# A change to a kernel

A Trainium2 kernel in raw Bass. Each change is traced through the code before it is run; then its result is given, and at the end why.

## The inputs

From the reference program:

~~~python
D_MODEL = 1024
BATCH = 1
SEQ = 256
DEPTH = 4
N_MIXERS = 3
EXPAND = 2
D_INNER = EXPAND * D_MODEL
CONF_KERNEL = 31
SHORT_KERNEL = 3
FOX_HEADS = 16
FOX_HEAD_DIM = D_INNER // FOX_HEADS
Q_BLOCK = 128
NORM_EPS = 1e-6
N_A = (DEPTH + 2) // 3
N_B = (DEPTH + 1) // 3
N_C = DEPTH // 3
DEPTH_2 = 1
HEAD_DIM = 64
REL_BUCKETS = 32
REL_MAX_DIST = 2048
A_HEADS = 8
A_IDX_HEADS = 4
A_IDX_DIM = 64
A_TOPK_MAX = 256
B_HEADS = 8
B_KV_HEADS = 2
B_GROUP = B_HEADS // B_KV_HEADS
B_CMP_LEN = 32
B_CMP_STRIDE = 16
B_SEL_LEN = 64
B_SEL_TOPK_MAX = 16
B_WINDOW = 512
B_Q_BLOCK = 64
C_GROUPS = ((128, 1), (512, 4), (2048, 16))
C_HEADS_PER_GROUP = 4
C_HEADS = C_HEADS_PER_GROUP * len(C_GROUPS)
C_PAD = 2048
REL_HEADS = A_HEADS + B_HEADS + C_HEADS
D_FF = ((8 * D_MODEL + 3 * 256 - 1) // (3 * 256)) * 256
IN_TOTAL = sum(IN_SIZES)
_gather_rows = jax.vmap(lambda a, i: a[i])
_drawn_inputs = setup_inputs
def setup_inputs(seed=0):
    out = dict(first_inputs(seed))
    for name, value in second_inputs(seed + 1).items():
        if name != "x":
            out[name + "_2"] = value
    return out
def setup_inputs(seed=0):
    import zlib
    import numpy as np
    out = dict(_drawn_inputs(seed))
    spreads = {}
    factors = {'a_conv_b': 3.17,
     'a_ln_b': 5.69,
     'b_q_norm': 3.242,
     'b_k_norm': 3.532,
     'qk_norm_g_2': 2.785}
    for name, (base, spread) in spreads.items():
        noise = np.random.default_rng([zlib.crc32(name.encode()), seed]).standard_normal(out[name].shape)
        drawn = base * np.exp(spread * noise) if base else spread * noise
        out[name] = jnp.asarray(drawn.astype(out[name].dtype))
    for name, factor in factors.items():
        out[name] = (out[name] * factor).astype(out[name].dtype)
    return out
~~~

## The kernel

This version passes the check below. Parts that the changes do not touch are left out, as marked.

~~~python
from contextlib import ExitStack
import numpy as np
import concourse.bass as bass
from concourse import mybir
F32 = mybir.dt.float32
F32R = mybir.dt.float32r
ALU = mybir.AluOpType
ACT = mybir.ActivationFunctionType
AX = mybir.AxisListType.X
P = 128
S = 256
TB = S // P
# ... lines 13 to 24 left out
HD = 64
# ... lines 26 to 51 left out
def constants():
# ... lines 53 to 61 left out
    for tb in range(TB):
# ... lines 63 to 78 left out
def program(nc, t, out):
    ctx = ExitStack()
    with ctx:
# ... lines 82 to 88 left out
        def sem(name):
            return ctx.enter_context(nc.semaphore(name))
# ... lines 91 to 114 left out
        vb_flat = sb("vb", TB * E)
        vb = vb_flat[:, :].rearrange("p (b n) -> p b n", b=TB)
# ... lines 117 to 138 left out
        xnat = yb[:, 0:8, :].rearrange("p k t -> p (k t)").rearrange("p (b d) -> p b d", b=TB)
# ... lines 140 to 147 left out
        bank = [ctx.enter_context(nc.psum_tensor(f"bank{i}", [P, 512], F32)) for i in range(8)]
# ... lines 149 to 161 left out
        gate_s = small[:, 16:16 + TB * 24].rearrange("p (b n) -> p b n", b=TB)
# ... lines 163 to 181 left out
        set_done = sem("set_done")
# ... lines 183 to 185 left out
        set_dve = sem("set_dve")
# ... lines 187 to 199 left out
        out_stored = sem("out_stored")
# ... lines 201 to 283 left out
        def hi_to(act, h_last):
            while hi_at[0] <= min(h_last, len(halves) - 1):
# ... lines 286 to 294 left out
                nc.scalar.copy(piece(whi, h)[:, :, 0:n], src).then_inc(hi_done, 1)
# ... lines 296 to 354 left out
        def evicted(kind, h):
            return (f_ev, 2 * FOX_PAIRS.index((kind, h // 4)) + 2)
# ... lines 357 to 442 left out
        def raw_low(dve, ph, g):
            for k in (2 * g, 2 * g + 1):
                dve.wait_ge(rh_done, KD * RAW.index(ph) + k + 1)
# ... lines 446 to 449 left out
        def gain_copy(act):
            act.wait_ge(set_done, 5)
            nc.scalar.copy(cols[:, 0:16], bank[4][:, 0:16]).then_inc(rows_copied, 1)
        def early_rows_copy(act):
            act.wait_ge(set_done, 6)
            nc.scalar.copy(cols[:, 88:184], bank[5][:, 0:96]).then_inc(rows_copied, 1)
            act.wait_ge(set_done, 7)
            nc.scalar.copy(convw[:, 0:496], bank[6][:, 0:496]).then_inc(rows_copied, 1)
        def late_rows_copy(act):
            act.wait_ge(set_done, 8)
            nc.scalar.copy(cols[:, 16:88], bank[6][:, 16:88])
            nc.scalar.copy(cols[:, 184:232], bank[6][:, 184:232]).then_inc(rows_copied, 1)
            act.wait_ge(set_done, 9)
            nc.scalar.copy(convw[:, 496:992], bank[3][:, 0:496]).then_inc(rows_copied, 1)
# ... lines 464 to 467 left out
        def tables_copy(act, vs):
            for v in vs:
                act.wait_ge(tab_done, v + 1)
                nc.scalar.copy(tabs[0:TABLES[v][1], v, :], bank[(2, 7)[v % 2]][0:TABLES[v][1], 0:TABLE]).then_inc(tab_copied, 1)
        def early_rows(pe):
            pe.wait_ge(early_rows_loaded, 16 * 7)
            nc.tensor.transpose(bank[5][:, 0:96], rows[0:96, 1, :], ident[0:96, 0:96]).then_inc(set_done, 1)
            for i in range(4):
                mm = nc.tensor.transpose(bank[6][:, 124 * i:124 * i + 124], rows[0:124, 3 + i, :], ident[0:124, 0:124])
            mm.then_inc(set_done, 1)
        def late_rows(pe):
# ... lines 479 to 481 left out
            nc.tensor.transpose(bank[6][:, 184:232], rows[0:48, 2, :], ident[0:48, 0:48]).then_inc(set_done, 1)
            for i in range(4):
                mm = nc.tensor.transpose(bank[3][:, 124 * i:124 * i + 124], rows[0:124, 7 + i, :], ident[0:124, 0:124])
            mm.then_inc(set_done, 1)
# ... lines 486 to 519 left out
        def norm_high(act, ph, g, u):
# ... lines 521 to 527 left out
            nc.scalar.copy(xh[:, 2 * g:2 * g + 2, :], sqb[:, 2 * g:2 * g + 2, :]).then_inc(xh_done, 1)
        def norm_low(dve, ph, g):
            dve.wait_ge(xh_done, 4 * RESPLIT.index(ph) + g + 1)
# ... lines 531 to 554 left out
        def proj_raw(pe, g, u, ph, opens=False, ends=False):
            b = f_bank if g is None else take_bank(pe, g)
            for a, h in enumerate(hs(u)):
# ... lines 558 to 560 left out
                for k in range(KD):
                    if opens and a == 0:
                        pe.wait_ge(rl_done, KD * RAW.index(ph) + k + 1)
# ... lines 564 to 578 left out
        def proj_T(pe, g, u, first=False, ph=0, at=None):
            b = at if at is not None else take_bank(pe, g)
            for a, h in enumerate(hs(u)):
# ... lines 582 to 587 left out
                for k in range(KD):
                    if first and a == 0 and is_split(h):
                        pe.wait_ge(xn_done, 4 * RESPLIT.index(ph) + k // 2 + 1)
# ... lines 591 to 599 left out
        def proj_N(pe, g, u):
# ... lines 601 to 603 left out
            for tb in range(TB):
# ... lines 605 to 706 left out
        def y_high(act, m, dst):
            act.wait_ge(y_raw, m + 1)
            nc.scalar.copy(dst, yr[:, m % 3, :]).then_inc(y_hid, 1)
        def y_low(dve, m, hi, dst):
            dve.wait_ge(y_hid, m + 1)
            nc.vector.tensor_tensor(dst, yr[:, m % 3, :], hi.bitcast(F32), ALU.subtract).then_inc(y_split, 1)
# ... lines 713 to 1060 left out
        def tr_pe(pe, A, j):
            for i, part in enumerate(A.jobs[j]["parts"]):
# ... lines 1063 to 1066 left out
                if part.get("cmp"):
                    for tb in range(TB):
# ... lines 1069 to 1073 left out
        def pt_act(act, A, j):
            for i, part in enumerate(A.jobs[j]["parts"]):
# ... lines 1076 to 1079 left out
                nc.scalar.copy(PT[0:rows_, p % 6, 0:w], bank[4 + p % 2][0:rows_, 0:w]).then_inc(A.pt_copied, 1)
# ... lines 1081 to 1107 left out
        c_cols = small[:, 176:176 + TB * FH]
# ... lines 1109 to 1136 left out
        def fox_act(act, n):
# ... lines 1138 to 1152 left out
            def high(stage):
                act.wait_ge(f_rr, stage + 1)
                nc.scalar.copy(rr_hl[stage][0:FH, :], rr[0:FH, :]).then_inc(f_hi, 1)
            for G in range(4):
                for i, u in enumerate(n["qk"][G]):
# ... lines 1158 to 1167 left out
                    if (G, i) == (1, 1):
                        act.wait_ge(f_ct, 1)
                        nc.scalar.copy(c_cols, bank[6][:, 0:TB * FH]).then_inc(f_cols, 1)
# ... lines 1171 to 1184 left out
            def evict(j):
# ... lines 1186 to 1189 left out
                for b in range(2):
# ... lines 1191 to 1193 left out
                    else:
                        nc.scalar.copy(vb[:, b, i * 4 * P:(i + 1) * 4 * P], bank[b][:, :]).then_inc(f_ev, 1)
# ... lines 1196 to 1214 left out
        def fox_dve(dve, n):
# ... lines 1216 to 1237 left out
            for G in range(4):
# ... lines 1239 to 1260 left out
                for b in range(4):
                    tile_ready(dve, n, G, b)
                    h = G // 2 * 8 + 2 * b
                    src, dst = bank[b][:, :].rearrange("p (r t) -> p r t", t=S), qk[:, h:h + 2, G % 2, :]
                    if G == 0:
                        nc.vector.tensor_tensor(dst, src, rr_both(), ALU.mult).then_inc(f_raw, 1)
                    else:
                        nc.vector.tensor_copy(dst, src).then_inc(f_raw, 1)
# ... lines 1269 to 1294 left out
        def fox_pe(pe, n):
# ... lines 1296 to 1330 left out
            def v_half(k0, h):
                split_ready(pe, h)
                wh, wl = piece(whi, h), piece(wlo, h)
                for kk in range(2):
                    k = k0 + kk
                    for tb in range(TB):
# ... lines 1337 to 1357 left out
            for G in range(4):
                for k in range(KD):
# ... lines 1360 to 1363 left out
                    if (G, k) == (1, 0):
                        pe.wait_ge(f_c, 4)
                        for tb in range(TB):
# ... lines 1367 to 1407 left out
        def cmp_weights(act, i):
            w0 = t["nsa_cmp_w_2"][0]
            dst = cwv if i == 2 else cwk[:, :, i * HD:(i + 1) * HD]
            act.dma_start(dst, w0[i // 2].rearrange("(l q) d e -> (q d) l e", q=2)).then_inc(cmpw_loaded, 16)
        def short_act(act, n):
            rms_act(act, n["ph"])
            for c in range(KE):
# ... lines 1415 to 1419 left out
                if c >= 2:
                    group_done(act, u)
                    wait(act, c_cu, c - 1)
                    nc.scalar.copy(ccg[:, c % 2, :], bank[g % 2][:, S:2 * S]).then_inc(c_cg, 1)
# ... lines 1424 to 1498 left out
        vflat = vb_flat[:, 0:TB * 1116].rearrange("p (b n) -> p b n", b=TB)
        rest = vb_flat[:, TB * 1116:TB * E]
# ... lines 1501 to 1564 left out
        def mix_copy(act, n, f):
# ... lines 1566 to 1568 left out
            nc.scalar.copy(mixt(2 * f), bank[g % 2][:, :].rearrange("p (a t) -> p a t", t=S)).then_inc(m_mix, 1)
        def o_high(act, j):
            ts = HI_AT.get(j, ())
            if ts:
                act.wait_ge(AM.o_done, ts[-1] + 1)
                y0 = Y_AT[ts[0]]
                nc.scalar.copy(y_hi[:, y0:y0 + len(ts), :], oT[:, ts[0]:ts[-1] + 1, :]).then_inc(oh_done, 1)
        def o_low(dve, j):
            ts = LO_AT.get(j, ())
            if ts:
                dve.wait_ge(oh_done, list(LO_AT).index(j) + 1)
# ... lines 1580 to 1590 left out
        def mixers_act(act, n):
            rms_act(act, n["ph"])
            def spread_rows():
                for at, qs in ((sel_early, EARLY), (sel_late, LATE)):
                    pairs = ident[0:32, 2 * qs[0]:2 * qs[-1] + 2].unsqueeze(2).to_broadcast((32, 2 * len(qs), HD))
                    nc.scalar.copy(at.rearrange("p (g e) -> p g e", e=HD), pairs).then_inc(m_hi, 1)
# ... lines 1597 to 1608 left out
            for i, (kind, g, u) in enumerate(n["in"]):
# ... lines 1610 to 1619 left out
                if kind == "raw":
# ... lines 1621 to 1627 left out
                    elif i >= 4:
                        nc.scalar.copy(slot, b[:, :]).then_inc(m_raw, 1)
                elif kind == "keys":
                    src = b[:, :].rearrange("p (a t) -> p a t", t=S)
                    for g2 in range(B_G):
                        for half in range(2):
                            ins = nc.scalar.copy(qk[64 * half:64 * half + 64, KS:KW + 1, g2, :], src[64 * g2:64 * g2 + 64, :, :])
# ... lines 1635 to 1638 left out
                elif kind == "nat":
                    wn = units[u][0]
                    src = b[:, :].rearrange("p (b n) -> p b n", b=TB)[:, :, 0:wn]
                    nc.scalar.copy(vflat[:, :, NAT_AT[i]:NAT_AT[i] + wn], src).then_inc(m_raw, 1)
                else:
                    src = b[:, :].rearrange("p (a t) -> p a t", t=S)
                    for q in range(2):
                        for g2 in range(B_G):
                            rows_ = slice(64 * g2, 64 * g2 + 64)
                            nc.scalar.copy(cmp_in[q][0:64, g2, :], src[rows_, q, :])
                            ins = nc.scalar.copy(cmp_in[q][64:P, g2, 0:S - 1], src[rows_, q, 1:S])
# ... lines 1650 to 1655 left out
                if i == 8:
                    act.wait_ge(k_mm, 1)
                    nc.scalar.copy(kraw, bank[4][:, 0:30]).then_inc(k_c, 1)
                    nc.scalar.activation(ksq, bank[4][:, 0:30], ACT.Square).then_inc(k_c, 1)
                    act.wait_ge(k_mm, 2)
                    nc.scalar.copy(vcT[0:64, :], bank[5][0:64, 0:30]).then_inc(k_v, 1)
# ... lines 1662 to 1670 left out
                if i == 16:
                    act.wait_ge(m_rr, 1)
                    nc.scalar.copy(mrr_hi, rr[0:32, :]).then_inc(m_hi, 1)
                if i == 10:
                    for g2 in range(2):
                        act.wait_ge(k_mm, 5)
                        nc.scalar.copy(vcN[:, g2, :], bank[5][0:NCMP, 64 + 64 * g2:128 + 64 * g2]).then_inc(k_v, 1)
# ... lines 1678 to 1707 left out
        def mix_high(act, d2):
            act.wait_ge(mixed, d2 + 1)
            nc.scalar.copy(m_hl[:, 2 * d2:2 * d2 + 2, :], mixt(2 * (8 + d2))).then_inc(mh_done, 1)
# ... lines 1711 to 1714 left out
        def mixers_dve(dve, n):
# ... lines 1716 to 1761 left out
            for tb in range(TB):
# ... lines 1763 to 1768 left out
            for r in range(TOPK // 8):
                for tb in range(TB):
# ... lines 1771 to 1775 left out
                for tb in range(TB):
# ... lines 1777 to 1782 left out
            for tb in range(TB):
# ... lines 1784 to 1917 left out
                    spreads(NU + 2 * f + a)
            def branch(p):
                h, c, ends, tiles = n["br"][p]
                b = br_bank(p)
                if p < 2:
                    pe.wait_ge(AM.ttr_done, 2 * NP)
                elif p < 4:
                    pe.wait_ge(m_mix, 12)
                elif p < 6:
                    pe.wait_ge(AM.pt_copied, NP)
                elif p < 8:
                    pe.wait_ge(AM.o_done, p + 3)
                else:
                    pe.wait_ge(br_used, p - 7)
                pe.wait_ge(ol_done, (1, 3, 7)[p // 4])
                split_ready(pe, h)
                wh, wl = piece(whi, h), piece(wlo, h)
                for a in range(2):
                    cs = slice(c + a * P, c + (a + 1) * P)
                    mm = products(b[:, a * S:(a + 1) * S], [((wh[:, k, cs], wl[:, k, cs]), (y_hi[:, y, :], h_lo[:, l, :]))
                                                            for k, (y, l) in enumerate(tiles)])
                if ends:
                    mm.then_inc(half_done, 1)
            for j in range(NJ + 2):
                if j < NJ:
                    qk_pe(pe, AM, j)
                    for f, a in filler_at(j):
                        mix_half(pe, n, f, a)
                else:
                    branch(j - NJ)
                if 1 <= j <= NJ:
                    tr_pe(pe, AM, j - 1)
                if j >= 2:
                    pv_pe(pe, AM, j - 2)
            for p in range(2, 12):
                branch(p)
            out_pe(pe, n, m_hl, m_hl[:, KD:2 * KD, :], KD, ml_done)
        def ffn_act(act, n):
            rms_act(act, n["ph"])
            for i, (g, u) in enumerate(n["gu"]):
                if i == 2:
                    for r in range(4):
                        norm_high(act, n["ph"], r, u)
                act_ahead(act, u)
                src = bank[g % 2]
                if i < 3:
                    raw_wait(act, n["ph"], i)
                    src = craw[i]
                else:
                    group_done(act, u)
                wait(act, y_raw, n["y0"] + i - 1 if i >= 2 else 0)
                nc.scalar.activation(sg[:, i % 2, :], src[:, 0:S], ACT.Silu).then_inc(h_silu, 1)
                if i >= 1:
                    y_high(act, n["y0"] + i - 1, y_lo[:, i - 1, :])
            y_high(act, n["y0"] + KF - 1, y_lo[:, KF - 1, :])
            out_act_ffn(act, n)
        def ffn_dve(dve, n):
            rms_dve(dve, n["ph"])
            for i, (g, u) in enumerate(n["gu"]):
                if i == 2:
                    for r in range(4):
                        norm_low(dve, n["ph"], r)
                dve_ahead(dve, u)
                src = bank[g % 2]
                if i == 1:
                    norm_dve_all(dve, n["ph"])
                if i < 3:
                    raw_scale(dve, n["ph"], i, g, u, craw[i])
                    src = craw[i]
                dve.wait_ge(h_silu, i + 1)
                nc.vector.tensor_tensor(y_slot(dve, n["y0"] + i), src[:, S:2 * S], sg[:, i % 2, :], ALU.mult).then_inc(y_raw, 1)
                if i >= 1:
                    y_low(dve, n["y0"] + i - 1, y_lo[:, i - 1, :], h_lo[:, i - 1, :])
            y_low(dve, n["y0"] + KF - 1, y_lo[:, KF - 1, :], h_lo[:, KF - 1, :])
            out_dve_ffn(dve, n)
        def ffn_pe(pe, n):
            for i, (g, u) in enumerate(n["gu"]):
                if i < 3:
                    proj_raw(pe, g, u, n["ph"], i == 0, i == 2)
                else:
# ... lines 1998 to 2003 stand in the diff
            def load(dst, src, done):
                sp.dma_start(dst, src).then_inc(done, 16)
            xv = t["x"][0].rearrange("(b p) d -> p b d", p=P)
            flat = t["a_conv_w"].rearrange("j a (k p) -> (j a k) p", p=P)
            def taps_load(i, done):
                load(rows[0:124, 3 + i, :], flat[124 * i:124 * i + 124, :], done)
            def early_load():
                for i, name in enumerate(("a_conv_b", "a_ln_g", "a_ln_b")):
                    load(rows[32 * i:32 * i + 32, 1, :], t[name].rearrange("a (k p) -> (a k) p", p=P), early_rows_loaded)
                for i in range(4):
                    taps_load(i, early_rows_loaded)
            def late_load():
                for name, r, r0, nr in row_src[1:]:
                    load(rows[r0:r0 + nr, r, :], t[name].rearrange("a (k p) -> (a k) p", p=P), late_rows_loaded)
                load(rows[48:49, 0, :], t["b_q_norm"], late_rows_loaded)
                load(rows[49:50, 0, :], t["b_k_norm"], late_rows_loaded)
                for i in range(2):
                    load(rows[50:56, 0, i * HD:(i + 1) * HD], t["qk_norm_g_2"][0], late_rows_loaded)
                load(rows[56:88, 0, :], t["nsa_cmp_pos_2"][0].rearrange("w (l q) d -> (w l) (q d)", q=2), late_rows_loaded)
                load(rows[0:48, 2, :], t["c_conv_w"][0].rearrange("a (k p) -> (a k) p", p=P), late_rows_loaded)
                for i in range(4, 8):
                    taps_load(i, late_rows_loaded)
                load(hot, t["hot"], table_loaded)
                load(small[0:32, 224:224 + HEADS2], t["rel_bias_2"], table_loaded)
                load(cst[:, 2 * P:C_END], t["cst"][:, 2 * P:C_END], rest_loaded)
                load(fb, t["b_f_bias"].rearrange("a h -> h a"), rest_loaded)
            load(cst[:, 0:2 * P], t["cst"][:, 0:2 * P], ident_loaded)
            for i in range(2):
                load(xnat[:, :, i * D // 2:(i + 1) * D // 2], xv[:, :, i * D // 2:(i + 1) * D // 2], x_loaded[i])
            name, r, r0, nr = row_src[0]
            load(rows[r0:r0 + nr, r, :], t[name].rearrange("a (k p) -> (a k) p", p=P), gain_loaded)
            for u, (_, parts) in enumerate(units):
                if u >= RING:
                    h = last(u - RING)
                    if is_split(h):
                        sp.wait_ge(hi_done, n_hi[h])
                        wait(sp, lo_dve, n_dve(h))
                        wait(sp, lo_pool, n_hi[h] - n_dve(h))
                    else:
                        sp.wait_ge(half_done, h + 1)
                if u == 1:
                    early_load()
                if u == 2:
# ... lines 2047 to 2052 stand in the diff
            pool.wait_ge(set_pool, 1)
            nc.gpsimd.memset(small[32:33, 224:224 + HEADS2], 1.0).then_inc(set_pool, 1)
            pool.wait_ge(set_pool, 2)
            conf_pool(pool, conf0)
            lo_pool_to(pool, last(short["out"][-1][2]))
            conf_pool(pool, conf1)
            lo_pool_to(pool, len(halves) - 1)
        @block.tensor
        def _(pe):
            pe.wait_ge(ident_loaded, 16)
            for i in range(4):
                pe.wait_ge(x_loaded[i // 2], 16)
                for a in range(2):
                    for tb in range(TB):
                        k = 2 * i + a
                        mm = nc.tensor.transpose(bank[i][:, a * S + tb * P:a * S + (tb + 1) * P], xnat[:, tb, k * P:(k + 1) * P], ident)
                mm.then_inc(set_done, 1)
            pe.wait_ge(gain_loaded, 16)
            nc.tensor.transpose(bank[4][:, 0:16], rows[0:16, 0, :], ident[0:16, 0:16]).then_inc(set_done, 1)
            conf_pe(pe, conf0)
            fox_pe(pe, fox)
            short_pe(pe, short)
# ... lines 2075 to 2081 stand in the diff
                        k = 2 * i + a
                        mm = nc.tensor.transpose(bank[2 + i][:, a * S + tb * P:a * S + (tb + 1) * P], xT[:, k, tb * P:(tb + 1) * P], ident)
                mm.then_inc(set_done, 1)
        @block.vector
        def _(dve):
            for i in range(4):
                dve.wait_ge(set_done, i + 1)
                nc.vector.tensor_copy(xT[:, 2 * i:2 * i + 2, :], bank[i][:, :].rearrange("p (a t) -> p a t", t=S)).then_inc(x_done, 1)
            conf_dve(dve, conf0)
            fox_dve(dve, fox)
            short_dve(dve, short)
# ... lines 2093 to 2104 stand in the diff
            conf_act(act, conf0)
            fox_act(act, fox)
            short_act(act, short)
# ... lines 2108 to 2118 stand in the diff
        "w_out_2", "w_ffn_in_2", "w_ffn_out_2", "rel_bias_2"]
def kernel(**inputs):
    import numpy as _np
    import concourse.bacc as _bacc
    from concourse import mybir as _mybir
    from concourse.bass_utils import run_bass_kernel_spmd as _run
    nc = _bacc.Bacc("TRN2", target_bir_lowering=False, num_devices=1)
    arrays, args = {}, {}
    cst, hot, sel = constants()
    given = [(name, _np.ascontiguousarray(inputs[name])) for name in _INS] + [("cst", cst), ("hot", hot), ("sel", sel)]
    for name, a in given:
        arrays[f"in_{name}_dram"] = a
        args[name] = nc.dram_tensor(f"in_{name}_dram", a.shape, _mybir.dt.from_np(a.dtype), kind="ExternalInput").ap()
    out = nc.dram_tensor("out_0_dram", (1, S, D), F32, kind="ExternalOutput").ap()
    program(nc, args, out)
    r = _run(nc, [arrays], core_ids=[0])
    return r.results[0]["out_0_dram"]
~~~

## The check

Each version is built for the chip and then run in the instruction-level simulator with its race detector on. The run must end, and the outputs must be finite and agree with the reference within bounds. A version can fail by a data race, a semaphore race, a deadlock, NaN or inf, wrong values, a read of memory that it has not written, or a refusal by the build. The simulator fills memory that was never written with NaN and refuses most reads of bytes that still belong to an earlier tile.

## Change 1, to the kernel above

~~~diff
--- before.py
+++ after.py
@@ -1998,6 +1998,12 @@
                     proj_T(pe, g, u, i == 3, n["ph"])
             out_pe_ffn(pe, n, y_lo, h_lo, KF, y_split, n["y0"])
         row_src = [("a_norm", 0, 0, 16), ("b_norm", 0, 16, 8), ("c_norm", 0, 24, 8), ("norm1_g_2", 0, 32, 8), ("norm2_g_2", 0, 40, 8)]
+        OUT_ORDER = (0, 1, 3, 2)
+        set_act = sem("set_act")
+        def out_src(i, tb):
+            return bank[2 + i][:, :].rearrange("p (a b d) -> p b a d", a=2, b=TB)[:, tb, :, :]
+        def out_dst(i, tb):
+            return xnat[:, :, 2 * i * P:(2 * i + 2) * P].rearrange("p b (a d) -> p b a d", a=2)[:, tb, :, :]
         block = ctx.enter_context(nc.Block())
         @block.sync
         def _(sp):
@@ -2047,6 +2053,13 @@
                     late_load()
                 for nk, at, width, src in parts:
                     sp.dma_start(raw(u, nk)[:, :, at:at + width], src).then_inc(unit_loaded[u % RING], 16)
+            ov = out[0].rearrange("(b p) d -> p b d", p=P)
+            for i, copied, n in ((0, set_act, 2), (1, set_act, 4), (3, set_dve, 2), (2, set_dve, 3)):
+                sp.wait_ge(copied, n)
+                if i == 2:
+                    sp.wait_ge(set_act, 5)
+                sp.dma_start(ov[:, :, 2 * i * P:(2 * i + 2) * P], xnat[:, :, 2 * i * P:(2 * i + 2) * P]).then_inc(out_stored, 16)
+            sp.wait_ge(out_stored, 64)
         @block.gpsimd
         def _(pool):
             nc.gpsimd.memset(eps, EPS).then_inc(set_pool, 1)
@@ -2075,7 +2088,7 @@
             conf_pe(pe, conf1)
             mixers_pe(pe, mixers)
             ffn_pe(pe, ffn)
-            for i in range(4):
+            for i in OUT_ORDER:
                 pe.wait_ge(x_done, 4 * NPH + i + 1)
                 for a in range(2):
                     for tb in range(TB):
@@ -2093,12 +2106,9 @@
             conf_dve(dve, conf1)
             mixers_dve(dve, mixers)
             ffn_dve(dve, ffn)
-            for i in range(4):
-                dve.wait_ge(set_done, 10 + i)
-                src = bank[2 + i][:, :].rearrange("p (a b d) -> p b a d", a=2, b=TB)
-                dst = xnat[:, :, 2 * i * P:(2 * i + 2) * P].rearrange("p b (a d) -> p b a d", a=2)
-                for tb in range(TB):
-                    nc.vector.tensor_copy(dst[:, tb, :, :], src[:, tb, :, :]).then_inc(set_dve, 1)
+            for i, tb in ((3, 0), (3, 1), (2, 1)):
+                dve.wait_ge(set_done, 10 + OUT_ORDER.index(i))
+                nc.vector.tensor_copy(out_dst(i, tb), out_src(i, tb)).then_inc(set_dve, 1)
         @block.scalar
         def _(act):
             act.wait_ge(set_pool, 1)
@@ -2108,11 +2118,9 @@
             conf_act(act, conf1)
             mixers_act(act, mixers)
             ffn_act(act, ffn)
-            ov = out[0].rearrange("(b p) d -> p b d", p=P)
-            for i in range(4):
-                act.wait_ge(set_dve, 2 * i + 2)
-                act.dma_start(ov[:, :, 2 * i * P:(2 * i + 2) * P], xnat[:, :, 2 * i * P:(2 * i + 2) * P]).then_inc(out_stored, 16)
-            act.wait_ge(out_stored, 64)
+            for i, tb in ((0, 0), (0, 1), (1, 0), (1, 1), (2, 0)):
+                act.wait_ge(set_done, 10 + OUT_ORDER.index(i))
+                nc.scalar.copy(out_dst(i, tb), out_src(i, tb)).then_inc(set_act, 1)
 _INS = ["x", "a_norm", "a_w_in", "a_conv_w", "a_conv_b", "a_ln_g", "a_ln_b", "a_w_out", "b_norm", "b_w_in", "b_f_bias",
         "b_q_norm", "b_k_norm", "b_w_out", "c_norm", "c_w_in", "c_conv_w", "c_w_out", "norm1_g_2", "norm2_g_2",
         "w_in_2", "qk_norm_g_2", "nsa_cmp_pos_2", "nsa_cmp_w_2", "w_branch_a_2", "w_branch_b_2", "w_branch_c_2",
~~~

### Trace

1. The hunks, in order.
- Hunk 1 adds `OUT_ORDER = (0, 1, 3, 2)`, the semaphore `set_act`, and the helpers `out_src(i, tb)` on PSUM `bank[2 + i]` and `out_dst(i, tb)` on `xnat`.
- Hunk 2 puts the four output DMAs on the sync queue. They wait on `set_act` and `set_dve`, increment `out_stored`, and end with a wait for 64.
- Hunk 3 runs the final PE transposes in `OUT_ORDER`. It touches `x_done`, `set_done`, `xT` and banks 2 to 5.
- Hunk 4 cuts VectorE's copies to (3,0), (3,1), (2,1): banks 5, 5, 4, counted on `set_dve`.
- Hunk 5 removes ScalarE's stores and their waits, and gives it copies (0,0), (0,1), (1,0), (1,1), (2,0): banks 2, 2, 3, 3, 4, counted on `set_act`.

2. The value of `set_done` before the final loop. The opening transposes give 4, the `bank[4][:, 0:16]` transpose gives 5, `early_rows` gives 6 and 7, and `late_rows` gives 8 and 9. This agrees with `late_rows_copy` waiting for 8 and 9, and with the old wait `10 + i` for the first final group.

3. The PE loop, with `mm.then_inc(set_done, 1)` on the last transpose of each group:
- trip 0: i=0, bank 2, k=0,1, `set_done` 10
- trip 1: i=1, bank 3, k=2,3, `set_done` 11
- trip 2: i=3, bank 5, k=6,7, `set_done` 12
- trip 3: i=2, bank 4, k=4,5, `set_done` 13

The Trainium skill, "PSUM — Partial Sum Buffer", states that matmuls start and complete in program order, so one increment on the last covers the group. Only PE increments `set_done` in the printed lines, so each value names one group.

4. Does the reorder read `xT` too early? The wait is `pe.wait_ge(x_done, 4 * NPH + i + 1)`, indexed by i and not by trip. Trip 2 waits for 4·NPH+4, the value the old code used for i=3. Trip 3 waits for 4·NPH+3, already met. Each group keeps its own threshold, and bank 4 is written later than before. Bank 5 is written after the same threshold as before, but now ahead of bank 4 on the PE queue; no wait is lost by that. The lines that increment `x_done` in the last phase are left out. A cycle needs `x_done` to depend on the final copies, which stand after `ffn_dve` and `ffn_act` on their queues, so the printed lines form none.

5. Consumer waits, `10 + OUT_ORDER.index(i)`: index(0)=0, index(1)=1, index(3)=2, index(2)=3. So i=0 waits for 10, i=1 for 11, i=3 for 12, i=2 for 13. These match step 3 line by line, so every copy follows the PE writes of its bank.

6. Shapes and coverage. `out_src` views 512 columns as a=2, b=2, d=128, matching the PE's `a * S + tb * P`. Fixing tb gives [128, 2, 128] with columns tb·128 and 256+tb·128. `out_dst` gives [128, 2, 128] at `xnat[:, tb, 256i : 256i+256]`. ScalarE covers (0,0), (0,1), (1,0), (1,1), (2,0) and VectorE covers (3,0), (3,1), (2,1): eight pairs, each once, destinations disjoint. ScalarE may read fp32 PSUM and write SBUF, and both operands take partitions from dim 0 with later steps inside the row.

7. The stores on the sync queue.
- i=0 waits `set_act >= 2`: copies (0,0), (0,1).
- i=1 waits `set_act >= 4`: adds (1,0), (1,1).
- i=3 waits `set_dve >= 2`: (3,0), (3,1).
- i=2 waits `set_dve >= 3` for (2,1) and `set_act >= 5` for (2,0).

The old wait `2 * i + 2` shows that `set_dve` starts at 0 here. Each semaphore has one incrementing engine with a strict FIFO queue, and the increments sit on the copies. Four DMAs add 16 each to `out_stored`, and the only wait is for the full 64. The DRAM column ranges 0, 256, 768 and 512 onward are disjoint. Every byte stored was written by a copy that its wait covers.

8. ScalarE now writes `xnat`, which aliases `yb[:, 0:8, :]`. Could an earlier reader of `yb` still be running? Each copy waits on `set_done >= 10`, which follows every earlier PE instruction and `x_done >= 4·NPH+1`. PE readers of those bytes are therefore complete. VectorE readers such as `y_low` increment `y_split`, which `out_pe_ffn` receives as an argument; its body is left out, and so is the placement of `y_lo` and `h_lo`. The printed lines show no overlap left open here.

9. The removed block carried `act.wait_ge(set_dve, ...)` and `act.wait_ge(out_stored, 64)`. Both have counterparts on the sync queue. After the change ScalarE has no wait on `set_dve`, and VectorE has no wait on `set_act`.

10. PSUM banks by engine. Banks 2 and 3 are read by ScalarE alone, and bank 5 by VectorE alone. Bank 4 is read by both: `nc.scalar.copy(out_dst(2, 0), out_src(2, 0))` and `nc.vector.tensor_copy(out_dst(2, 1), out_src(2, 1))`. ScalarE reads columns 0–127 and 256–383, and VectorE reads 128–255 and 384–511. Both span all 128 partitions, so all four quadrants of bank 4 are shared.

11. Does anything order those two reads? ScalarE's only wait before (2,0) is `set_done >= 13`, and VectorE's only wait before (2,1) is the same `set_done >= 13`. One PE increment releases both. The waits on `set_act` 5 and `set_dve` 3 sit on the sync queue, after both copies, and hold back neither. The Trainium skill, "PSUM — Partial Sum Buffer", states that two different engines on one bank and quadrant at once raise `PSUM_COLLISION`, a ScalarE read with a VectorE read included, and also at disjoint columns; it says to guard by bank and quadrant and not by address. The two reads are an unordered pair on bank 4. In the old code VectorE made both reads in its own queue.

12. Other bank pairings. While PE writes bank 5 and then bank 4, ScalarE reads banks 2 and 3 and VectorE reads bank 5 only after 12. PE never returns to a bank after its increment. ScalarE's earlier reads of banks precede on its queue; the body of `out_act_ffn` is left out.

13. Weighing. Counts, coverage, shapes and store waits all close, so a deadlock, a semaphore race, stale reads and wrong values are not expected from the printed lines. The one fault found is the pair of reads of `bank[4]` from ScalarE and VectorE, which lack an ordering edge on every schedule, whether or not they overlap in time. The doubt is whether the race detector counts two reads of disjoint columns as a bank conflict; the Trainium skill does not say. Since the hardware rule covers this exact pairing, the forecast is a data race in the form of a PSUM bank conflict on bank 4 at the end of the run.

Verdict before the run: it fails with a data race (chance of passing: 27 in 100).

### Result

The version failed with a data race.

~~~text
PsumBankConflict: PSUM bank conflict (core 0): Activation READ(bank4) and the earlier DVE READ(bank4) both use PSUM bank 4, partitions 0-31, and nothing orders them: the earlier instruction is DVE instruction #2125 and engine Activation is only synchronized with DVE instructions through #2122.
Prior Instruction I-17033 : DVE TensorCopy wait:S[set_done]>=13 out=[dt.float32@wide_59_set+1536:[[9728, 128], [1, 256]]] in=[dt.float32@bank4_set+128:[[512, 128], [256, 2], [1, 128]]]  update:S[set_dve]++1
Current Instruction I-20199 : ACT TensorCopy wait:S[set_done]>=13 out=[dt.float32@wide_59_set+512:[[9728, 128], [1, 256]]] in=[dt.float32@bank4_set:[[512, 128], [256, 2], [1, 128]]]  update:S[set_act]++1
~~~

## Trying a fix

Steps 10 and 11 found it: the message pairs ScalarE's (2, 0) read with DVE #2125, the (2, 1) read, both on `set_done` 13. ScalarE knows DVE only through #2122. Giving each bank one reader supplies the order; VectorE takes both bank 4 copies.

~~~diff
--- before.py
+++ after.py
@@ -2055,8 +2055,6 @@
                     sp.dma_start(raw(u, nk)[:, :, at:at + width], src).then_inc(unit_loaded[u % RING], 16)
             ov = out[0].rearrange("(b p) d -> p b d", p=P)
-            for i, copied, n in ((0, set_act, 2), (1, set_act, 4), (3, set_dve, 2), (2, set_dve, 3)):
+            for i, copied, n in ((0, set_act, 2), (1, set_act, 4), (3, set_dve, 2), (2, set_dve, 4)):
                 sp.wait_ge(copied, n)
-                if i == 2:
-                    sp.wait_ge(set_act, 5)
                 sp.dma_start(ov[:, :, 2 * i * P:(2 * i + 2) * P], xnat[:, :, 2 * i * P:(2 * i + 2) * P]).then_inc(out_stored, 16)
             sp.wait_ge(out_stored, 64)
@@ -2107,5 +2105,5 @@
             mixers_dve(dve, mixers)
             ffn_dve(dve, ffn)
-            for i, tb in ((3, 0), (3, 1), (2, 1)):
+            for i, tb in ((3, 0), (3, 1), (2, 0), (2, 1)):
                 dve.wait_ge(set_done, 10 + OUT_ORDER.index(i))
                 nc.vector.tensor_copy(out_dst(i, tb), out_src(i, tb)).then_inc(set_dve, 1)
@@ -2119,5 +2117,5 @@
             mixers_act(act, mixers)
             ffn_act(act, ffn)
-            for i, tb in ((0, 0), (0, 1), (1, 0), (1, 1), (2, 0)):
+            for i, tb in ((0, 0), (0, 1), (1, 0), (1, 1)):
                 act.wait_ge(set_done, 10 + OUT_ORDER.index(i))
                 nc.scalar.copy(out_dst(i, tb), out_src(i, tb)).then_inc(set_act, 1)
~~~

ScalarE reads only banks 2 and 3 in the final copies, VectorE only banks 5 and 4, so no bank has two readers there. Each engine makes four copies; the stores wait for `set_act` 2 and 4 and `set_dve` 2 and 4, and every count is reached. The eight pairs stay covered once each. The remaining risk is a fault in the output stores or in the aliasing of `xnat` that the bank conflict hid, which seems small. Chance of passing: 90 in 100.

The patched version passed the check.

The run confirms that the final copies and store waits pass with one reader per bank; the patched version was not run on a chip. The patch cures the fault: bank 4 is read in VectorE's queue alone. It gives up the split of bank 4's two copies between the engines, and keeps the reordered transposes, the sync-queue stores and ScalarE's copies from banks 2 and 3. In the printed final loops no other bank is read by both engines. A wait that orders the two copies of bank 4 would also answer the message; that was not run.

## Why change 1 failed

The deciding rule comes from the Trainium skill, "PSUM — Partial Sum Buffer": two different engines on one bank and quadrant at once collide, read against read and at disjoint columns too. Before the change VectorE made every final copy in its own queue, which protected these lines.

A chip would be harmed whenever the two reads overlap in time. That skill page reports status 1004 and wrong data for colliding readers; this kernel on a chip was not run.

The trace in hindsight. Steps 10 and 11 decided it, and they hold. The result settles step 13's doubt: the detector counts two reads of disjoint columns in one bank as a conflict.

Steps 4, 8 and 12 rested on left-out lines: the `x_done` increments, `out_pe_ffn`, the placement of `y_lo` and `h_lo`, and `out_act_ffn`. Step 7 inferred the start of `set_dve` at 0 from the old wait. The patched version keeps the reordered transposes, ScalarE's writes to `xnat` for i=0 and 1, and the sync-queue stores, and the check raised nothing on them. The trace named no second fault, and the runs showed none.

To carry over. When PSUM evacuation copies are divided between ScalarE and VectorE, list each engine's bank and quadrant. If one is shared, the two copies must be ordered, by a semaphore wait or a chain of waits, or be given to one engine's queue, even for reads of disjoint columns; a common wait on the matmul's semaphore does not order them. The need for an order between them holds for accesses by any two of TensorE, ScalarE and VectorE on one bank and quadrant, writes included.
